# A change to a kernel

A Trainium2 kernel in raw Bass. Each change is traced through the code before it is run; then its result is given, and at the end why.

## The inputs

From the reference program:

~~~python
D_MODEL = 1024
BATCH = 1
SEQ = 1024
DEPTH = 1
DEC_BATCH = 8
DEC_SEQ = 1
PAST_LEN = 2048
PAGE_SIZE = 128
N_HEADS = 8
KV_HEADS = 2
HEADS_PER_GROUP = N_HEADS // KV_HEADS
HEAD_DIM = 64
Q_DIM = N_HEADS * HEAD_DIM
KV_DIM = KV_HEADS * HEAD_DIM
CMP_LEN = 32
CMP_STRIDE = 16
CMP_HID = 2 * HEAD_DIM
SEL_LEN = 64
N_SEL_BLOCKS = 16
WINDOW = 512
Q_BLOCK = 128
GM_GROUPS = 4
GM_CHUNK = 128
GM_DIM = D_MODEL // 2
GM_GROUP_DIM = GM_DIM // GM_GROUPS
D_FF = -(-8 * D_MODEL // (3 * 256)) * 256
PLE_DIM = 256
N_BUCKETS = 32
MAX_DISTANCE = 128
EPS = 1e-6
NEG_INF = -1e30
FORCE_SCORE = 1e6
IN_DIM = Q_DIM + 6 * KV_DIM + 3 * N_HEADS + 2 * GM_DIM + 2 * D_MODEL
kernel_name = 'nsa_gmlp_parallel_hybrid_step'
~~~

The reference program's inputs, by name, type and shape:

~~~text
x_prompt: float32 [1, 1024, 1024]
x_sample: float32 [8, 1, 1024]
cache_cmp_kv: float32 [1, 160, 128, 2, 2, 64]
cache_slc_kv: float32 [1, 160, 128, 2, 2, 64]
state_win_kv: float32 [1, 8, 512, 2, 2, 64]
page_table: int32 [8, 16]
p_prompt: float32 [1, 1, 1024, 256]
p_sample: float32 [1, 8, 1, 256]
rel_bias: float32 [32, 8]
ln_mix_pre: float32 [1, 1024]
w_in: float32 [1, 1024, 4376]
cmp_pe_k: float32 [1, 32, 64]
cmp_w1_k: float32 [1, 2048, 128]
cmp_w2_k: float32 [1, 128, 64]
cmp_pe_v: float32 [1, 32, 64]
cmp_w1_v: float32 [1, 2048, 128]
cmp_w2_v: float32 [1, 128, 64]
gm_ln_g: float32 [1, 512]
gm_ln_b: float32 [1, 512]
gm_ws: float32 [1, 4, 128, 128]
gm_bs: float32 [1, 4, 128]
w_branch_nsa: float32 [1, 512, 1024]
w_branch_gm: float32 [1, 512, 1024]
w_out: float32 [1, 1024, 1024]
ln_mix_post: float32 [1, 1024]
ln_ffn_pre: float32 [1, 1024]
w_ffn_gate: float32 [1, 1024, 2816]
w_ffn_up: float32 [1, 1024, 2816]
w_ffn_down: float32 [1, 2816, 1024]
ln_ffn_post: float32 [1, 1024]
w_ple: float32 [1, 256, 1024]
w_ple_gate: float32 [1, 1024, 1024]
ln_ple_post: float32 [1, 1024]
~~~

## The kernel

This version passes the check below. Parts that the changes do not touch are left out, as marked.

~~~python
import itertools
from contextlib import ExitStack
import concourse.bass as bass
from concourse import mybir
F32 = mybir.dt.float32
F32R = mybir.dt.float32r
I32 = mybir.dt.int32
ALU = mybir.AluOpType
ACT = mybir.ActivationFunctionType
AX = mybir.AxisListType.X
P = 128
D = 1024
# ... lines 13 to 47 left out
class Stage:
# ... lines 49 to 53 left out
    def sems(self, names):
        new = [self.k.nc.alloc_semaphore(f"{self.name}_{n}") for n in names.split()]
        self.mine += new
        return new
# ... lines 58 to 64 left out
def build(nc, g, out, scratch, kept):
    with ExitStack() as ctx:
# ... lines 67 to 96 left out
        k.ident = sb("ident", [P, P])
# ... lines 98 to 112 left out
        k.QZ = sb("QZ", [P, 2, 2, 2, P], F32R)
# ... lines 114 to 179 left out
def load_x(k):
    nc, g = k.nc, k.g
    with Stage(k, "load") as st:
# ... lines 183 to 185 left out
        x_in = st.sems(" ".join(f"x_in_{t}" for t in range(9)))
        gains_turned, gains_out, near_in, repeated, row_done, row_out, pid_done, eye_in, const_in, ones_set, transposed, copied_even, copied_odd, rel_in, rel_sub, pid_in, pid_mul, squared = st.sems(
# ... lines 188 to 202 left out
        def _(sp):
            sp.dma_start(k.ident[:], g["eye"]).then_inc(eye_in, 16)
# ... lines 205 to 216 left out
            sp.dma_start(k.scratch.rearrange("h n -> (h n)").rearrange("(a p x) -> p a x", p=P, x=384),
                         row.unsqueeze(1).to_broadcast([P, H, 384])).then_inc(k.rows_stored, 16)
# ... lines 219 to 221 left out
        def _(act):
            act.dma_start(k.relb[0:32, :], g["rel_bias"]).then_inc(rel_in, 16)
            act.dma_start(far, g["rel_bias"][31:32, :].to_broadcast([32, H])).then_inc(rel_in, 16)
# ... lines 225 to 238 left out
        def _(pe):
            pe.wait_ge(eye_in, 16)
            for t in range(9):
# ... lines 242 to 245 left out
                for c in range(DC):
                    last = nc.tensor.transpose(ps[:, t % 3, c * P:c * P + m], xtok[0:m, t, c * P:(c + 1) * P],
                                               k.ident[0:m, 0:m])
# ... lines 249 to 255 left out
                if t == 6:
                    pe.wait_ge(const_in, 80)
                    pe.wait_ge(pid_mul, 4)
                    nc.tensor.transpose(tb[:, 0, 16:56], rows, k.ident[0:40, 0:40]).then_inc(gains_turned, 1)
        @block.vector
        def _(dve):
# ... lines 262 to 265 left out
            nc.vector.tensor_copy(spread, k.ident[0:16, 0:16].unsqueeze(2).to_broadcast([16, 16, 8])).then_inc(pid_mul, 1)
# ... lines 267 to 270 left out
            nc.vector.tensor_scalar(RB.rearrange("p (r h) -> p r h", h=H), k.relb[:].unsqueeze(1).to_broadcast([33, 16, H]), -1.0, None,
# ... lines 272 to 275 left out
            for t in range(0, 9, 2):
                m = P if t < TT else B
                if t == 4:
                    dve.wait_ge(pid_mul, 3)
                    dve.wait_ge(pid_done, 1)
                    nc.vector.scalar_tensor_tensor(out=k.pid[:], in0=tb[:, 0, 0:B], scalar=8.0, in1=sixteenth_f.to_broadcast([P, B]),
# ... lines 282 to 297 left out
class SquareSum:
    def __init__(self, k, st):
        self.k = k
        self.go, self.squared, self.summed = st.sems("ssq_go ssq_squared ssq_summed")
# ... lines 302 to 314 left out
def norm_stage(k, name, src, residual=None, onto=None, spill=False, known=False):
    nc = k.nc
    with Stage(k, name) as st:
        ps = st.psum("ps", [P, NT, 512])
        squared, summed, mean, inverse, root, scaled, added_pool, added, spilled = st.sems(
# ... lines 320 to 386 left out
class NormSplit:
    def __init__(self, k, st, gain, rstd):
        self.k, self.gain, self.rstd = k, gain, rstd
        self.scaled, self.hi_done, self.lo_done = st.sems("h_scaled h_hi h_lo")
# ... lines 391 to 410 left out
class GainSplit:
    def __init__(self, k, st, gain, src):
        self.k, self.gain, self.src = k, gain, src
        self.hi_done, self.lo_done = st.sems("h_hi h_lo")
# ... lines 415 to 429 left out
def row_spread(k, flat, rs):
    for t in range(9):
        m = P if t < TT else B
        x = k.nc.tensor.transpose(flat[:, t * P:t * P + m], rs[0:m, t:t + 1].to_broadcast([m, P]), k.ident[0:m, 0:m])
    return x
class RowRoot:
    def __init__(self, k, st, name):
        self.k = k
        self.rs = k.tiny[:, 0:9]
        self.cleared, self.mean, self.inverse, self.rooted = st.sems(" ".join(f"{name}_{x}" for x in ("cleared", "mean", "inverse", "rooted")))
# ... lines 440 to 473 left out
def project(k):
    nc, g, out, w = k.nc, k.g, k.out, k.g["w_in"]
    NG = 4
    with Stage(k, "proj") as st:
        acc = st.psum("acc", [P, 2, NT, 512])
        tp = st.psum("tp", [P, 2, 512])
        mm_done, acc_free, acted, tr_done, tp_free, hi_done, split_done, split_half, inverse, rooted, spilled, samples_copied = st.sems(
            "mm_done acc_free acted tr_done tp_free hi_done split_done split_half inverse rooted spilled samples_copied")
        gm_in, w_turned, w_masked, stats, norm, v_ready, biased, gated, smp_t, smp, v_stored = st.sems(
# ... lines 483 to 518 left out
        def _(sp):
            sp.dma_start(k.kept, k.Z[:, 13104:21360]).then_inc(spilled, 16)
            for j, (kind, i) in enumerate(tiles):
# ... lines 522 to 531 left out
                if j == 6:
                    sp.wait_ge(spilled, 16)
                    sp.wait_ge(h.lo_done, DC)
                    sp.dma_start(gb, g["gm_ln_g"].to_broadcast([P, GM])).then_inc(gm_in, 16)
                    sp.dma_start(bb, g["gm_ln_b"].to_broadcast([P, GM])).then_inc(gm_in, 16)
                    sp.dma_start(wraw, g["gm_ws"].rearrange("(g t) s -> t g s", g=NG)).then_inc(gm_in, 16)
                    sp.dma_start(upper, g["upper"]).then_inc(gm_in, 16)
                    sp.dma_start(bs, g["gm_bs"].rearrange("g t -> (g t)").unsqueeze(0).to_broadcast([P, 512])
                                 .rearrange("p (g t) -> p g t", g=NG)).then_inc(gm_in, 16)
                    sp.dma_start(w00, g["gm_ws"].rearrange("(g t) s -> g t s", g=NG)[:, 0, 0].unsqueeze(0).to_broadcast([P, NG]),
# ... lines 542 to 586 left out
        def _(pe):
            def turn(x):
# ... lines 589 to 594 left out
                for q in range(3):
                    pe.wait_ge(tp_free, n + q - 1)
                    bank = (n + q) % 2
                    if q < 2:
                        for t in range(4):
                            last = nc.tensor.transpose(tp[:, bank, t * P:t * P + m], tmp[0:m, (4 * q + t) * P:(4 * q + t + 1) * P],
                                                       k.ident[0:m, 0:m])
                    else:
                        last = nc.tensor.transpose(tp[0:B, bank, 0:m], tmp[0:m, T:N], k.ident[0:m, 0:m])
                    last.then_inc(tr_done, 1)
            def spread():
                pe.wait_ge(rooted, 1)
                for q in range(3):
                    if q == 2:
                        pe.wait_ge(tp_free, 1)
                    if q < 2:
                        for t in range(4):
                            last = nc.tensor.transpose(tp[:, q, t * P:(t + 1) * P], rs[:, 4 * q + t:4 * q + t + 1].to_broadcast([P, P]),
                                                       k.ident[:])
                    else:
                        last = nc.tensor.transpose(tp[:, 0, 0:B], rs[0:B, TT:TT + 1].to_broadcast([B, P]), k.ident[0:B, 0:B])
                    last.then_inc(tr_done, 1)
            for u, x in enumerate(users):
                kind, i = x
                if kind == "gm":
# ... lines 620 to 628 left out
                    if i == 0:
                        for q in range(NG):
                            last = nc.tensor.transpose(tp[:, 1, q * B:(q + 1) * B], k.vtok[0:B, TT, q * P:(q + 1) * P],
                                                       k.ident[0:B, 0:B])
# ... lines 633 to 648 left out
                if x == ("u", 1):
                    pe.wait_ge(gm_in, 96)
                    pe.wait_ge(tp_free, 3 + 3 * len(turned))
                    for q in range(NG):
                        last = nc.tensor.transpose(tp[:, 0, q * P:(q + 1) * P], wraw[:, q, :], k.ident[:])
# ... lines 654 to 705 left out
        def _(dve):
# ... lines 707 to 724 left out
            def mixed(u):
                i = users[u][1]
                dve.wait_ge(mm_done, u + 1)
                nc.vector.tensor_tensor(mix[:, i % 2, :].rearrange("p (c t) -> p c t", c=TT),
                                        acc[:, u % 2].rearrange("p n w -> p (n w)")[:, 0:T].rearrange("p (c t) -> p c t", c=TT),
                                        bs[:, i, :].unsqueeze(1).to_broadcast([P, TT, P]), ALU.add).then_inc(acc_free, 1)
# ... lines 731 to 760 left out
            nc.vector.tensor_tensor(wT, tp[:, 0, :].rearrange("p (g t) -> p g t", g=NG),
                                    upper.unsqueeze(1).to_broadcast([P, NG, P]), ALU.mult).then_inc(w_masked, 1)
# ... lines 763 to 769 left out
            for a, b, m in ((0, TT, P), (TT, 9, B)):
                v = k.vtok[0:m, a:b, :]
                nc.vector.tensor_tensor(v, v, gb[0:m, :].unsqueeze(1).to_broadcast([m, b - a, GM]), ALU.mult).then_inc(stats, 1)
            dve.wait_ge(stats, 30)
            evacuate(at["u", 3])
            nc.vector.tensor_tensor(k.vtok[:, 0:TT, :], k.vtok[:, 0:TT, :], bb.unsqueeze(1).to_broadcast([P, TT, GM]),
# ... lines 776 to 808 left out
def compress(k):
    nc, g = k.nc, k.g
    with Stage(k, "cmp") as st:
# ... lines 812 to 814 left out
        w1_hi, w1_lo, tp_hi, regrouped_k, regrouped_v, w2_in, w2_cleared, pe_copied, tr_done, tp_copied, pre_done, silu_done, kv_done, kv_copied, vc_cleared = st.sems(
# ... lines 816 to 860 left out
        def _(pe):
            def turn(s, i):
                n = rows[s]
                for q in range(4 * i, 4 * i + 4):
# ... lines 865 to 869 left out
                    for j in range(4):
                        f = (j % 2) * 1024 + (2 * (q % 4) + j // 2) * P
                        last = nc.tensor.transpose(tp[:, q % 4, j * P:j * P + n], src[0:n, f:f + P], k.ident[0:n, 0:n])
# ... lines 873 to 995 left out
    out = [(k.sel[0:33, 0:128], oh[:, 0:128]),
           (k.sel[0:33, 128:256].rearrange("q (r p) -> q r p", r=16),
            oh[:, OH_SLC:OH_ALL].rearrange("q (r p) -> q r p", r=16)[:, :, 120:128]),
           (k.sel[0:33, 256:384].rearrange("q (r n) -> q r n", r=4),
            oh[:, OH_WIN:OH_SLC].rearrange("q (r n) -> q r n", r=4)[:, :, 96:128]),
           (k.sel[0:NCS, 384:417], g["overlap"]), (k.sel[0:64, 420:484], g["same_group"]),
           (k.sel[0:24, 484:492], g["head_of"]), (k.sel[0:24, 492:495], g["branch_of"])]
    return out
def gather_past(k, pool, b):
    pool.indirect_dma_start(out=k.past[b], out_offset=None, in_=k.g["cache_slc_kv"],
                            in_offset=bass.IndirectOffsetOnAxis(ap=k.pid[:, b:b + 1], axis=0)).then_inc(k.gathered[b], 16)
def sample_attention(k):
    nc, g = k.nc, k.g
    R = B * H
    with Stage(k, "smp") as st:
        tp = st.psum("tp", [P, 2, 512])
        sc = st.psum("sc", [P, 5, 512])
        misc = st.psum("misc", [P, 512])
        win_in = st.sems(" ".join(f"win_in_{j}" for j in range(4)))
        nb_in, cmp_set, bc_set, edge, keys_hi, keys_lo, keys_lo1, before_in, cleared, placed, qs_placed, q_ready, wide, gate_rows, gp_turned, group_out, scored_cmp, negated, exped_cmp, inverted_cmp, scaled, turned_cmp, turned_out, imp1, imp1_out, imp, imp_out, ranked, spread, mask_out, gates_done, gates_out, new_done, new_out = st.sems(
            "nb_in cmp_set bc_set edge keys_hi keys_lo keys_lo1 before_in cleared placed qs_placed q_ready wide gate_rows gp_turned group_out scored_cmp negated exped_cmp inverted_cmp scaled turned_cmp turned_out "
            "imp1 imp1_out imp imp_out ranked spread mask_out gates_done gates_out new_done new_out")
        win_done, turned, act_copied, dve_copied, self_done, scored, minimum, win_min, exped, selves, totals, pv_done, o_part, o_turned, o_done, zeroed = st.sems(
            "win_done turned act_copied dve_copied self_done scored minimum win_min exped selves totals pv_done o_part o_turned o_done zeroed")
        past = [x.rearrange("p (r f) -> p r f", r=16) for x in k.past]
        GW = k.CW[:].rearrange("p (j r f) -> p j r f", j=4, r=4)
        kT = [k.W[:].rearrange("p a c m -> p (a c m)").rearrange("p (j n) -> p j n", j=4),
              k.E[:, 2304:4352].rearrange("p (j n) -> p j n", j=4)]
        c = k.sel
        ohc, ohs, ohw = c[0:33, 0:128], c[0:33, 128:256].rearrange("q (r p) -> q r p", r=16), c[0:33, 256:384].rearrange(
            "q (r n) -> q r n", r=4)
        OV, G64, head_of, branch_of = c[0:NCS, 384:417], c[0:64, 420:484], c[0:24, 484:492], c[0:24, 492:495]
        e = k.E[:, 4352:5632]
        padded = e[:, 0:1152]
        QM = e[:, 0:256].rearrange("p (b x) -> p b x", b=B)
        LG = e[0:24, 256:512].rearrange("p (b x) -> p b x", b=B)
        SPREAD = e[0:64, 512:768].rearrange("p (b x) -> p b x", b=B)
        SAMPLE = e[0:B, 768:1024].rearrange("p (b x) -> p b x", b=B)
        RBP = e[0:33, 1024:1152].rearrange("p (j x) -> p j x", j=4)
        PCT = e[0:NCS, 1152:1216]
        on = [k.ONr[:, N * i:N * i + 1024] for i in range(4)]
        PA, PB, PW = on[0], on[1], on[2][:, 0:512]
        VR = on[2][:, 512:1024].rearrange("p (i v f) -> p i v f", i=2, v=2)
        PT = on[3][:, 0:640].rearrange("p (c j h) -> p c j h", c=20, j=4)
        GP4 = on[3][0:64, 640:896].rearrange("p (q m) -> p q m", q=4)
        MASK = on[3][:, 640:896].rearrange("p (i n) -> p i n", i=2)
        OH = on[3][:, 896:1024]
        at = [0]
        def room(words, rows=R):
            a = at[0]
            at[0] += words
            return on[0][0:rows, a:a + words]
        QS, relb64 = room(576, P), room(64, 33)
        S, IM, SC, cnt, MQ, MF, quarter, row, nmc, lc, lic, GP = (room(128)[:, 0:NCS], room(33), room(44), room(8), room(8), room(33),
                                                                  room(4), room(3), room(1), room(1), room(1), room(64))
        before = on[1][0:R, 592:856]
        LGR = on[1][0:24, 528:592]
        C1, C2 = (on[1][0:R, 264 * i:264 * i + 264].rearrange("p (j i) -> p j i", j=8) for i in range(2))
        nm, selfs, lay, total, F = (k.tiny[:, a:b] for a, b in ((0, 2), (2, 4), (4, 10), (10, 12), (12, 14)))
        gates = k.tiny2[:, 0:6].rearrange("p (i r) -> p i r", i=2)
        vnew = k.kvtok[0:B, TT, :].rearrange("p (r s f) -> p r s f", r=3, s=2)[:, 1:3, 1, :]
        units = [[(q, j) for pair in ((0,), (1,), (2,), (3,)) for j in pair for q in range(2)] + [(q, j) for q in range(2, 5) for j in range(4)]
                 for i in range(2)]
        units[0] = [(0, 0), (0, 1), (1, 0), (1, 1), (0, 2), (1, 2), (0, 3), (1, 3)] + units[0][8:]
        uses, copier, counts = [], {}, {"act": 0, "dve": 0}
        for i in range(2):
            for q, j in units[i]:
                uses.append(("keys", i, q, j))
            for x in (4, 0, 1, 2, 3):
                uses.append(("p", i, x, 0))
        for n, u in enumerate(uses):
            who = "act" if u[0] == "keys" and (n < 8 or u[3] % 2 == 0) else "dve"
# ... lines 1068 to 1073 stand in the diff
        block = st.block()
        @block.sync
        def _(sp):
            for q in range(4):
                a = (1 + 8 * q) * NSEL
                sp.dma_start(before[16 * q:16 * q + 16], g["before"][:, a:a + 8 * NSEL].to_broadcast([16, 8 * NSEL])).then_inc(before_in, 16)
            for b in range(B):
                if b == 4:
                    sp.wait_ge(pv_done, 1)
                sp.dma_start(GW[:, b % 4], g["state_win_kv"][b, :, :].rearrange("(n r) f -> n r f", r=4)).then_inc(win_in[b % 4], 16)
            sp.wait_ge(k.rows_stored, 16)
            sp.wait_ge(scored, 10)
            shifted = k.scratch.rearrange("h n -> (h n)")[127:127 + P * 3071].rearrange("(i w) -> i w", w=3071)
            for h in range(H):
                sp.dma_start(k.NB[:, h, :], shifted[:, 384 * h:384 * h + 256]).then_inc(nb_in, 16)
            for b in (6, 7):
                sp.wait_ge(k.gathered[b], 16)
            for c in range(4):
                sp.dma_start(k.Q[:, c, 0:T], k.q_spill[:, c, :]).then_inc(k.q_back, 16)
            for spill, x in zip(k.og_spill, (k.OG[:, :, 0:T], k.OG[:, :, T:N])):
                sp.dma_start(x, spill).then_inc(k.og_back, 16)
            sp.wait_ge(nb_in, 16 * H)
        @block.gpsimd
        def _(pool):
            gather_past(k, pool, 5)
            for b in (6, 7):
                pool.wait_ge(pv_done, 1)
                gather_past(k, pool, b)
            for b in range(B):
                pool.wait_ge(k.gathered[b], 16)
            pool.wait_ge(win_done, 2)
            pool.wait_ge(keys_hi, 1)
            nc.gpsimd.tensor_tensor(k.KL[g0_], k.KT[g0_, :, 0:T], k.KH[g0_, 0].bitcast(F32), ALU.subtract).then_inc(keys_lo, 1)
            pool.wait_ge(pv_done, 2)
            nc.gpsimd.memset(k.BC[:, :, 0:48], 0.0).then_inc(bc_set, 1)
            nc.gpsimd.memset(k.BC[:, :, 63:119], -NEG).then_inc(bc_set, 1)
            pool.wait_ge(nb_in, 16 * H)
            nc.gpsimd.tensor_copy(k.BC[:, :, 48:63], k.NB[:, :, 16:256].rearrange("p h (m x) -> p h m x", x=16)[:, :, :, 15]).then_inc(bc_set, 1)
            pool.wait_ge(bc_set, 3)
            pool.wait_ge(keys_lo, 1)
        def tp_bank(pe, u):
            n = uses.index(u)
            if n >= 2:
                wait_copied(pe, uses[n - 2])
            return tp[:, n % 2, :]
        @block.tensor
        def _(pe):
            def keys(i, q, j):
                if q == 0:
                    pe.wait_ge(k.gathered[4 * i + j], 16)
# ... lines 1124 to 1129 stand in the diff
                last.then_inc(turned, 1)
            def scores(i, q):
                for j in range(4):
                    wait_copied(pe, ("keys", i, q, j))
                if i:
                    pe.wait_ge(exped, 3)
                for j in range(4):
                    nc.tensor.matmul(sc[32 * j:32 * j + 32, q, :], QM[:, 4 * i + j, :], kT[q % 2][:, j, :], start=True, stop=False)
                if q < 4:
                    near = sc[:, q, :].rearrange("p (r n) -> p r n", r=4)[:, :, 120:128]
                    last = nc.tensor.matmul(near, RBP, ohs[:, 4 * q:4 * q + 4, :], start=False, stop=True)
                else:
                    near = sc[:, q, :].rearrange("p (r n) -> p r n", r=4)[:, :, 96:128]
                    last = nc.tensor.matmul(near, RBP, ohw, start=False, stop=True)
                last.then_inc(scored, 1)
            def self_scores(i):
                pe.wait_ge(zeroed, 1)
                if i:
                    pe.wait_ge(o_done, 2)
                for kv in range(2):
                    for j in range(4):
                        b = 4 * i + j
                        nc.tensor.matmul(misc[32 * j:32 * j + 32, 384 + kv:385 + kv], QM[:, b, :], k.KT[:, kv, T + b:T + b + 1],
                                         start=True, stop=False)
                    last = nc.tensor.matmul(misc[:, 384 + kv:385 + kv], RBP, ohc[:, NCS:P], start=False, stop=True)
                last.then_inc(self_done, 1)
            def compressed_values(i):
                for j in range(4):
                    b = 4 * i + j
                    nc.tensor.matmul(misc[32 * j:32 * j + H, 256:384], PCT[:, b * H:(b + 1) * H], k.VC[0:NCS, b, :], start=True, stop=True)
# ... lines 1160 to 1165 stand in the diff
                last.then_inc(turned, 1)
            def values(i, x):
                wait_copied(pe, ("p", i, x, 0))
                for y in range(4):
                    for j in range(4):
                        rhs = past[4 * i + j][:, 4 * x + y, P:2 * P] if x < 4 else GW[:, j, y, P:2 * P]
                        a = 0 if x < 4 else P
                        last = nc.tensor.matmul(misc[32 * j:32 * j + H, a:a + P], PT[:, 4 * x + y, j, :], rhs,
                                                start=(x in (0, 4) and y == 0), stop=(x in (3, 4) and y == 3))
                if x == 4:
                    last.then_inc(win_done, 1)
                if x == 3:
                    last.then_inc(pv_done, 1)
            def finish(i):
                compressed_values(i)
                turn_p(i, 4)
                for x in (4, 0, 1, 2, 3):
                    if x != 3:
                        turn_p(i, (x + 1) % 5)
# ... lines 1185 to 1190 stand in the diff
                nc.tensor.matmul(sc[0:R, 2, 0:NCS], QS[:, b * R:(b + 1) * R], k.KC[:, b, 0:NCS], start=(b == 0), stop=False)
            nc.tensor.matmul(sc[0:R, 2, 0:NCS], relb64, ohc[:, 0:NCS], start=False, stop=True).then_inc(scored_cmp, 1)
            pe.wait_ge(wide, 7)
            pe.wait_ge(gate_rows, 2)
            pe.wait_ge(q_ready, 2)
            nc.tensor.matmul(sc[0:R, 3, 0:3], LGR, branch_of, start=True, stop=True)
            for i in range(2):
                last = nc.tensor.matmul(sc[:, 3, 8 + 3 * i:11 + 3 * i], LG[:, 4 * i:4 * i + 4, :], branch_of, start=True, stop=True)
            last.then_inc(gates_done, 1)
            for i in range(2):
                for v in range(2):
                    a = 256 * i + P * v
                    last = nc.tensor.matmul(sc[:, 4, a:a + P], SAMPLE[:, 4 * i:4 * i + 4, :], vnew[:, v, :], start=True, stop=True)
            last.then_inc(new_done, 1)
            nc.tensor.transpose(sc[0:R, 1, 0:R], GP, k.ident[0:R, 0:R]).then_inc(gp_turned, 1)
            keys(0, 0, 0)
            keys(0, 0, 1)
            pe.wait_ge(scaled, 1)
            nc.tensor.transpose(sc[0:NCS, 0, 0:R], S, k.ident[0:R, 0:R]).then_inc(turned_cmp, 1)
            keys(0, 1, 0)
            pe.wait_ge(turned_out, 1)
            pe.wait_ge(gates_out, 2)
            nc.tensor.matmul(sc[0:R, 3, 64:64 + NSEL], PCT, OV, start=True, stop=True).then_inc(imp1, 1)
            pe.wait_ge(imp1_out, 3)
            nc.tensor.matmul(sc[0:R, 2, 0:NSEL], GP, IM, start=True, stop=True)
            for q in range(4):
                last = nc.tensor.matmul(sc[0:R, 2, 36:44], GP4[:, q, :], IM[:, 1 + 8 * q:9 + 8 * q], start=(q == 0), stop=(q == 3))
            last.then_inc(imp, 1)
            keys(0, 1, 1)
            keys(0, 0, 2)
            keys(0, 1, 2)
            self_scores(0)
            pe.wait_ge(ranked, 6)
            pe.wait_ge(group_out, 1)
            for i in range(2):
                last = nc.tensor.matmul(sc[:, 3, P + 32 * i:P + 32 * i + 32], SPREAD[:, 4 * i:4 * i + 4, :], MF[:, 0:32],
                                        start=True, stop=True)
            last.then_inc(spread, 1)
            keys(0, 0, 3)
            keys(0, 1, 3)
            pe.wait_ge(imp_out, 1)
            pe.wait_ge(mask_out, 1)
            pe.wait_ge(new_out, 1)
            for i in range(2):
                if i:
                    for q, j in units[i][0:8]:
                        keys(i, q, j)
                    self_scores(i)
                for q in range(5):
                    scores(i, q)
                    if q < 3:
                        for j in range(4):
                            keys(i, q + 2, j)
                finish(i)
        def copy_keys(eng, copy, done, i, q, j):
            u = ("keys", i, q, j)
            eng.wait_ge(turned, uses.index(u) + 1)
            if 5 * i + q >= 2:
                eng.wait_ge(scored, 5 * i + q - 1)
            if i and q < 2:
                eng.wait_ge(scored, 5)
            copy(kT[q % 2][:, j, :], tp[:, uses.index(u) % 2, :]).then_inc(done, 1)
        @block.scalar
        def _(act):
            def copy(dst, src):
                return nc.scalar.activation(dst, src, ACT.Copy)
            def keys_here(i, some):
                for q, j in some:
                    if copier[("keys", i, q, j)][0] == "act":
                        copy_keys(act, copy, act_copied, i, q, j)
            act.wait_ge(cleared, 2)
            for i in range(2):
                own = slice(i * HD, (i + 1) * HD)
                nc.scalar.activation(QM[own, :, 4 * i:4 * i + 4], k.QS8[own].rearrange("p c b -> p b c"), ACT.Copy,
                                     scale=-1.0).then_inc(q_ready, 1)
            nc.scalar.activation(SAMPLE[:, :, 0:H], k.ident[0:B, 0:B].unsqueeze(2).to_broadcast([B, B, H]), ACT.Copy).then_inc(wide, 1)
            nc.scalar.activation(RBP[:, :, 0:H], k.relb[:].unsqueeze(1).to_broadcast([33, 4, H]), ACT.Copy, scale=-1.0).then_inc(wide, 1)
            act.wait_ge(k.sel_in, 7 * 16)
            own = G64.rearrange("p (m x) -> p m x", x=4)[:, :, 0]
            nc.scalar.activation(GP.rearrange("p (q m) -> p q m", q=4), own.unsqueeze(1).to_broadcast([R, 4, 16]), ACT.Copy).then_inc(wide, 1)
            for q in range(4):
                nc.scalar.activation(GP4[:, q, 16 * q:16 * q + 16], own, ACT.Copy).then_inc(wide, 1)
            act.wait_ge(negated, 1)
            nc.scalar.activation(S, sc[0:R, 2, 0:NCS], ACT.Exp, bias=nmc, accum_out=lc).then_inc(exped_cmp, 1)
            act.wait_ge(new_done, 1)
            nc.scalar.activation(VR, sc[:, 4, :].rearrange("p (i v f) -> p i v f", i=2, v=2), ACT.Copy).then_inc(new_out, 1)
            for i in range(2):
                keys_here(i, units[i])
                act.wait_ge(minimum, 5 * i + 5)
                if i:
                    act.wait_ge(totals, 1)
                    act.wait_ge(o_part, 2)
                    act.wait_ge(turned, 25)
                act.wait_ge(win_min, 2 * i + 2)
                nc.scalar.activation(PW, sc[:, 4, :], ACT.Exp, bias=nm[:, 1:2], scale=-1.0, accum_out=lay[:, 3:4]).then_inc(exped, 1)
                nc.scalar.activation(PA, sc[:, 0:2, :].rearrange("p q n -> p (q n)"), ACT.Exp, bias=nm[:, 0:1], scale=-1.0,
                                     accum_out=lay[:, 0:1]).then_inc(exped, 1)
                nc.scalar.activation(PB, sc[:, 2:4, :].rearrange("p q n -> p (q n)"), ACT.Exp, bias=nm[:, 0:1], scale=-1.0,
                                     accum_out=lay[:, 1:2]).then_inc(exped, 1)
                for r in range(2):
                    nc.scalar.activation(lay[:, 2 + 3 * r:3 + 3 * r], selfs[:, r:r + 1], ACT.Exp, bias=nm[:, r:r + 1],
                                         scale=-1.0).then_inc(selves, 1)
            act.wait_ge(scored, 10)
            for to in (g0_, g1_):
                nc.scalar.activation(k.KH[to, 0], k.KT[g0_, :, 0:T], ACT.Copy).then_inc(keys_hi, 1)
            act.wait_ge(win_done, 2)
            for to in (g1_, g0_):
                nc.scalar.activation(k.KH[to, 1], k.KT[g1_, :, 0:T], ACT.Copy).then_inc(keys_hi, 1)
            act.wait_ge(keys_hi, 4)
        @block.vector
        def _(dve):
            nc.vector.memset(QS, 0.0).then_inc(qs_placed, 1)
            nc.vector.tensor_copy(relb64.rearrange("p (b h) -> p b h", b=B), k.relb[:].unsqueeze(1).to_broadcast([33, B, H])).then_inc(qs_placed, 1)
            dve.wait_ge(qs_placed, 2)
            for i in range(2):
                own = slice(i * HD, (i + 1) * HD)
                nc.vector.tensor_copy(QS[own].rearrange("p (b x) -> p b x", b=B)[:, :, 4 * i:4 * i + 4],
                                      k.QS8[own].rearrange("p c b -> p b c")).then_inc(qs_placed, 1)
            nc.vector.memset(padded, 0.0).then_inc(cleared, 1)
            nc.vector.memset(GP4, 0.0).then_inc(cleared, 1)
            dve.wait_ge(k.sel_in, 7 * 16)
            dve.wait_ge(cleared, 2)
            heads = k.gfm[:].unsqueeze(2).to_broadcast([24, B, H]), head_of.unsqueeze(1).to_broadcast([24, B, H])
            nc.vector.tensor_tensor(LG[:, :, 0:H], heads[0], heads[1], ALU.mult).then_inc(gate_rows, 1)
            nc.vector.tensor_tensor(LGR.rearrange("p (b h) -> p b h", b=B), heads[0], heads[1], ALU.mult).then_inc(gate_rows, 1)
            for x in (IM[:, 0:1], IM[:, 31:33]):
                nc.vector.memset(x, FORCE / 4).then_inc(imp1_out, 1)
            nc.vector.memset(MF[:, 0:1], 0.0).then_inc(zeroed, 1)
            nc.vector.memset(misc[:, 0:384], 0.0).then_inc(zeroed, 1)
            nc.vector.memset(lay[:, 4:5], 0.0).then_inc(zeroed, 1)
            nc.vector.tensor_reduce(quarter, k.ident[0:R, 0:R].rearrange("p (q m) -> p q m", q=4), AX, ALU.add).then_inc(placed, 1)
            dve.wait_ge(scored_cmp, 1)
            nc.vector.tensor_reduce(nmc, sc[0:R, 2, 0:NCS], AX, ALU.max, negate=True).then_inc(negated, 1)
            dve.wait_ge(gates_done, 1)
            nc.vector.tensor_copy(gates, sc[:, 3, 8:14].rearrange("p (i r) -> p i r", i=2)).then_inc(gates_out, 1)
            nc.vector.tensor_copy(row, sc[0:R, 3, 0:3]).then_inc(gates_out, 1)
            dve.wait_ge(gp_turned, 1)
            dve.wait_ge(cleared, 2)
            nc.vector.tensor_copy(SPREAD[:, :, 0:H], sc[0:R, 1, 0:R].rearrange("p (b h) -> p b h", b=B)).then_inc(group_out, 1)
            dve.wait_ge(exped_cmp, 1)
            nc.vector.reciprocal(lic, lc).then_inc(inverted_cmp, 1)
            dve.wait_ge(inverted_cmp, 1)
            nc.vector.tensor_scalar(S, S, lic, None, ALU.mult).then_inc(scaled, 1)
            dve.wait_ge(turned_cmp, 1)
            nc.vector.tensor_copy(PCT, sc[0:NCS, 0, 0:R]).then_inc(turned_out, 1)
            dve.wait_ge(imp1, 1)
            nc.vector.tensor_copy(IM[:, 1:31], sc[0:R, 3, 65:95]).then_inc(imp1_out, 1)
            dve.wait_ge(imp, 1)
            nc.vector.tensor_copy(SC, sc[0:R, 2, 0:44]).then_inc(imp_out, 1)
            dve.wait_ge(imp_out, 1)
            one = SC[:, 0:NSEL].unsqueeze(1).to_broadcast([R, 8, NSEL])
            other = SC[:, 36:44].unsqueeze(2).to_broadcast([R, 8, NSEL])
            nc.vector.tensor_tensor(C1, one, other, ALU.is_gt).then_inc(ranked, 1)
            nc.vector.tensor_tensor(C2, one, other, ALU.is_equal).then_inc(ranked, 1)
            dve.wait_ge(ranked, 2)
            dve.wait_ge(before_in, 64)
            nc.vector.tensor_tensor(C2, C2, before.rearrange("p (j i) -> p j i", j=8), ALU.mult).then_inc(ranked, 1)
            dve.wait_ge(ranked, 3)
            nc.vector.tensor_tensor(C1, C1, C2, ALU.add).then_inc(ranked, 1)
            dve.wait_ge(ranked, 4)
            nc.vector.tensor_reduce(cnt, C1, AX, ALU.add).then_inc(placed, 1)
            dve.wait_ge(placed, 2)
            nc.vector.tensor_scalar(MQ, cnt, float(TOPK) - 0.5, -NEG, ALU.is_ge, ALU.mult).then_inc(ranked, 1)
            dve.wait_ge(ranked, 5)
            dve.wait_ge(zeroed, 3)
            nc.vector.tensor_tensor(MF[:, 1:33].rearrange("p (q j) -> p q j", q=4), MQ.unsqueeze(1).to_broadcast([R, 4, 8]),
                                    quarter.unsqueeze(2).to_broadcast([R, 4, 8]), ALU.mult).then_inc(ranked, 1)
            dve.wait_ge(spread, 1)
            nc.vector.tensor_copy(MASK.rearrange("p i (j y) -> p (i j) y", y=4),
                                  sc[:, 3, P:P + 64].unsqueeze(2).to_broadcast([P, 64, 4])).then_inc(mask_out, 1)
            dve.wait_ge(mask_out, 1)
            def keys_here(i, some):
                for q, j in some:
                    if copier[("keys", i, q, j)][0] == "dve":
                        copy_keys(dve, nc.vector.tensor_copy, dve_copied, i, q, j)
            def attention_constants():
                nc.vector.memset(k.KCS[:, :, NCP:HD].bitcast(F32), 0.0).then_inc(cmp_set, 1)
                for to in (g0_, g1_):
                    nc.vector.tensor_copy(k.KCS[to, 0, 0:NCP], k.KC[g0_, 8, 0:NCP]).then_inc(cmp_set, 1)
                    nc.vector.tensor_copy(k.KCS[to, 1, 0:NCP], k.KC[g1_, 8, 0:NCP]).then_inc(cmp_set, 1)
                dve.wait_ge(cmp_set, 5)
                for x, own in enumerate((g0_, g1_)):
                    nc.vector.tensor_tensor(k.KCS[own, 2, 0:NCP], k.KC[own, 8, 0:NCP], k.KCS[own, x, 0:NCP].bitcast(F32),
                                            ALU.subtract).then_inc(cmp_set, 1)
                dve.wait_ge(k.att_in, 32)
                first = k.gtok[:, 0, :].rearrange("p (h r) -> p h r", r=3)[:, :, 0]
                nc.vector.tensor_scalar(first, first, k.tiny2[:, 6:7], None, ALU.mult).then_inc(edge, 1)
                nc.vector.tensor_scalar(k.WM[:], k.WM[:], -1.0, None, ALU.mult).then_inc(edge, 1)
            def selected_minimum(i, q):
                dve.wait_ge(scored, 5 * i + q + 1)
                dve.wait_ge(minimum, 5 * i + q + 1)
                x = sc[:, q, :].rearrange("p (r n) -> p r n", r=4)
# ... lines 1383 to 1388 stand in the diff
                if i:
                    dve.wait_ge(selves, 2)
                nc.vector.tensor_copy(selfs, misc[:, 384:386]).then_inc(minimum, 1)
                for q in range(5):
                    if q < 3:
                        keys_here(i, units[i][8 + 4 * q:12 + 4 * q])
                    if q < 4:
                        selected_minimum(i, q)
                dve.wait_ge(scored, 5 * i + 5)
                nc.vector.tensor_reduce(nm[:, 1:2], sc[:, 4, :], AX, ALU.min).then_inc(win_min, 1)
                dve.wait_ge(win_min, 2 * i + 1)
                nc.vector.tensor_tensor(nm[:, 1:2], nm[:, 1:2], selfs[:, 1:2], ALU.min).then_inc(win_min, 1)
                for x in (4, 0, 1, 2, 3):
                    u = ("p", i, x, 0)
                    dve.wait_ge(turned, uses.index(u) + 1)
                    nc.vector.tensor_copy(PT[:, 4 * x:4 * x + 4], tp[:, uses.index(u) % 2, :]
                                          .rearrange("p (c j h) -> p c j h", c=4, j=4)[:, :, :, 0:H]).then_inc(dve_copied, 1)
                dve.wait_ge(exped, 3 * i + 3)
                dve.wait_ge(selves, 2 * i + 2)
                nc.vector.tensor_reduce(total, lay.rearrange("p (r x) -> p r x", r=2), AX, ALU.add).then_inc(totals, 1)
                dve.wait_ge(totals, 3 * i + 1)
                nc.vector.reciprocal(F, total).then_inc(totals, 1)
                dve.wait_ge(totals, 3 * i + 2)
                nc.vector.tensor_tensor(F, F, gates[:, i, 1:3], ALU.mult).then_inc(totals, 1)
                dve.wait_ge(totals, 3 * i + 3)
                if i:
                    dve.wait_ge(keys_hi, 3)
                    nc.vector.tensor_tensor(k.KL[g1_], k.KT[g1_, :, 0:T], k.KH[g1_, 1].bitcast(F32), ALU.subtract).then_inc(keys_lo1, 1)
                dve.wait_ge(new_out, 1)
                dve.wait_ge(pv_done, i + 1)
                a, b_ = VR[:, i, 0, :], VR[:, i, 1, :]
                nc.vector.scalar_tensor_tensor(out=a, in0=a, scalar=lay[:, 2:3], in1=misc[:, 0:P], op0=ALU.mult, op1=ALU.add).then_inc(o_part, 1)
                nc.vector.scalar_tensor_tensor(out=b_, in0=b_, scalar=lay[:, 5:6], in1=misc[:, P:2 * P], op0=ALU.mult, op1=ALU.add).then_inc(o_part, 1)
                nc.vector.tensor_scalar(OH, misc[:, 2 * P:3 * P], gates[:, i, 0:1], None, ALU.mult).then_inc(o_part, 1)
                dve.wait_ge(o_part, 5 * i + 3)
                nc.vector.scalar_tensor_tensor(out=OH, in0=a, scalar=F[:, 0:1], in1=OH, op0=ALU.mult, op1=ALU.add).then_inc(o_part, 1)
                dve.wait_ge(o_part, 5 * i + 4)
                nc.vector.scalar_tensor_tensor(out=OH, in0=b_, scalar=F[:, 1:2], in1=OH, op0=ALU.mult, op1=ALU.add).then_inc(o_part, 1)
                dve.wait_ge(o_turned, i + 1)
                for gr in range(2):
                    h0 = slice(gr * HD, (gr + 1) * HD)
                    nc.vector.tensor_copy(k.ON[h0, :, T + 4 * i:T + 4 * i + 4],
                                          misc[h0, 0:P].rearrange("p (j x) -> p x j", j=4)[:, 4 * gr:4 * gr + 4, :]).then_inc(o_done, 1)
                if i == 0:
                    attention_constants()
            dve.wait_ge(keys_lo1, 1)
            dve.wait_ge(cmp_set, 7)
            dve.wait_ge(edge, 2)
            dve.wait_ge(o_done, 4)
            dve.wait_ge(gates_out, 2)
            dve.wait_ge(group_out, 1)
def prompt_attention(k):
    nc = k.nc
    S = 8 * TT
    with Stage(k, "att") as st:
        sS = st.psum("slc", [P, 1024])
        sW = st.psum("win", [P, 1024])
        tp = st.psum("tp", [P, 3, 512])
        op = st.psum("op", [P, 512])
        q_hi, q_ready, scored_s, scored_w, biased, neg_s, neg_w, exp_s, exp_w, factor_s, factor_w, p_ready, pt_done, act_copied, dve_copied, pv_done, o_copied, cleared, x_back = st.sems(
            "q_hi q_ready scored_s scored_w biased neg_s neg_w exp_s exp_w factor_s factor_w p_ready pt_done act_copied dve_copied pv_done o_copied cleared x_back")
        xr = k.X[:].rearrange("p c t -> p (c t)")
        PR = [k.Hr[:, 0:1792], k.Hr[:, 1792:3584], xr[:, 5920:7712]]
        flat = [xr[:, 4128:5920], k.Hr[:, 3584:5376], k.Hr[:, 5376:7168]]
        QT = k.QT
        small = k.tiny
        nm = [small[:, 0:3], small[:, 3:6]]
        l = [small[:, 6:9], small[:, 9:12], small[:, 12:15]]
        li = [k.tiny2[:, 0:3], k.tiny2[:, 3:6]]
        lo = [k.tiny2[:, 6:7], k.tiny2[:, 7:8]]
        plan, ng, g0, copier = [], [], [], []
        counts = {"act": 0, "dve": 0}
# ... lines 1461 to 1485 left out
        def evacuate(s, q):
            m = min(4, len(blocks(s)) - 4 * q)
            bank = (g0[s] + q) % 3
            return turned_group(s, q, m), tp[:, bank, 0:m * P].rearrange("p (j n) -> p j n", n=P)
# ... lines 1490 to 1503 left out
        def _(pe):
            def queries(s):
                _, c, gr, _ = plan[s]
                return k.QT[:, (s // 4) % 2, (s // 2) % 2, gr, :], k.QZ[:, (s // 4) % 2, (s // 2) % 2, gr, :]
# ... lines 1508 to 1537 left out
            def turns(s):
                t, c, gr, wb = plan[s]
                cols = blocks(s)
                for q in range(ng[s]):
# ... lines 1542 to 1547 left out
                    for j, a in enumerate(cols[4 * q:4 * q + 4]):
                        last = nc.tensor.transpose(tp[:, g % 3, j * P:(j + 1) * P], PR[s % 3][:, a:a + P], k.ident[:])
# ... lines 1550 to 1631 left out
        def _(dve):
            def queries(i):
# ... lines 1634 to 1640 left out
                for gr in range(2):
# ... lines 1642 to 1646 left out
                    nc.vector.tensor_copy(k.QZ[own, i % 2, :, gr, :], QT[own, i % 2, :, gr, :].bitcast(F32)).then_inc(q_ready, 1)
# ... lines 1648 to 1713 left out
            nc.vector.memset(k.QZ[:].bitcast(F32), 0.0).then_inc(cleared, 1)
# ... lines 1715 to 1730 left out
def merge(k):
    nc, g, w = k.nc, k.g, k.g["w_in"]
    with Stage(k, "merge") as st:
        acc = st.psum("acc", [P, 2, NT, 512])
        gates_done, branch_done, scaled, sig, gated, merged, hi_done, split_half, split_done, bw_hi, bw_done, b_hi, b_lo = st.sems(
# ... lines 1736 to 1861 left out
def out_projection(k):
    nc, g = k.nc, k.g
    with Stage(k, "out") as st:
        acc = st.psum("acc", [P, 2, NT, 512])
        mm_done, acc_free, hi_done, split_done, m_hi, m_lo, x_back = st.sems(
# ... lines 1867 to 1925 left out
def ffn(k):
    nc, g = k.nc, k.g
    with Stage(k, "ffn") as st:
        acc = st.psum("acc", [P, 8, 512])
        gate_done, up_done, silu_done, gated, scaled, rescaled, spread, mixed, x_new, squared2, summed2, r_copied, spilled, zeroed = st.sems(
            "gate_done up_done silu_done gated scaled rescaled spread mixed x_new squared2 summed2 r_copied spilled zeroed")
        h_hi, h_lo, c_hi, c_split, eaten, scaled_x, t_sum, t_hi, b_hi, built, stored, x_back = st.sems(
            "h_hi h_lo c_hi c_split eaten scaled_x t_sum t_hi b_hi built stored x_back")
        w_hi, w_lo, w_sum, product, copied, taken, d_hi, d_split, half_done, acc_free, a_hi, a_lo, slot_ok = st.sems(
            "w_hi w_lo w_sum product copied taken d_hi d_split half_done acc_free a_hi a_lo slot_ok")
        w_in = st.sems("w_in_11 w_in_12 w_in_21 w_in_22")
        d_in = st.sems("d_in_0 d_in_1")
        raw_in = st.sems("raw_first raw_rest raw_staged raw_17 raw_18 raw_19 raw_20 raw_21")
# ... lines 1939 to 2111 left out
        def _(pe):
# ... lines 2113 to 2167 left out
            nc.tensor.matmul(mean[1], k.ident[:], zeros, start=True, stop=False)
# ... lines 2169 to 2186 left out
            nc.tensor.matmul(mean[1], k.ident[:], zeros, start=False, stop=True).then_inc(roots[1].mean, 1)
# ... lines 2188 to 2190 left out
            for t in range(9):
                m = P if t < TT else B
                to = flat2[:, t * P:t * P + m] if t < TT else flat2s
                last = nc.tensor.transpose(to, roots[1].rs[0:m, t:t + 1].to_broadcast([m, P]), k.ident[0:m, 0:m])
# ... lines 2195 to 2518 left out
def ple(k):
    nc, g = k.nc, k.g
    with Stage(k, "ple") as st:
# ... lines 2522 to 2524 left out
        p_in, e_in, tr_done, tr_copied, gate_done, e_done, e_copied, sig, gated, hi_done, split_done, spread, r_copied, mixed, x_new, x_hi, x_lo, scaled = st.sems(
# ... lines 2526 to 2531 left out
        zeroed, squared7, gained, x_turned, x_copied, y_turned, summed, stores = st.sems(
# ... lines 2533 to 2563 left out
        def _(pe):
            row_sums(k, acc[:, 0, 0, 0:9], k.ssq).then_inc(root.mean, 1)
            pe.wait_ge(p_in, 32)
            for n in range(2):
                for t in range(4):
                    last = nc.tensor.transpose(tp[:, n, t * P:(t + 1) * P], ptok[:, 4 * n + t, 0:P], k.ident[:])
# ... lines 2570 to 2572 left out
            for n in range(2, 6):
                q = n % 3
                pe.wait_ge(tr_copied, n - 1)
                if q < 2:
                    for t in range(4):
                        last = nc.tensor.transpose(tp[:, n % 2, t * P:(t + 1) * P], ptok[:, 4 * q + t, P:2 * P], k.ident[:])
                else:
                    c = n // 3
                    last = nc.tensor.transpose(tp[:, n % 2, 0:B], ptok[0:B, TT, c * P:(c + 1) * P], k.ident[0:B, 0:B])
# ... lines 2582 to 2608 left out
            def turn(to, src, t, done):
                m = P if t < TT else B
                for c in range(DC):
                    last = nc.tensor.transpose(to[0:m, c * P:(c + 1) * P], src[:, c, t * P:t * P + m], k.ident[:])
# ... lines 2613 to 2615 left out
            nc.tensor.matmul(mean, k.ident[:], zeros, start=True, stop=False)
# ... lines 2617 to 2625 left out
            nc.tensor.matmul(mean, k.ident[:], zeros, start=False, stop=True).then_inc(end.mean, 1)
# ... lines 2627 to 2806 left out
~~~

## The check

Each version is built for the chip and then run in the instruction-level simulator with its race detector on. The run must end, and the outputs must be finite and agree with the reference within bounds. A version can fail by a data race, a semaphore race, a deadlock, NaN or inf, wrong values, a read of memory that it has not written, or a refusal by the build. The simulator fills memory that was never written with NaN and refuses most reads of bytes that still belong to an earlier tile.

## Change 1, to the kernel above

~~~diff
--- before.py
+++ after.py
@@ -1068,6 +1068,8 @@
             counts[who] += 1
             copier[u] = (who, counts[who])
         copied = {"act": act_copied, "dve": dve_copied}
+        (dense_in,) = st.sems("dense_in")
+        dense = k.QZ[:].rearrange("p a b c m -> p (a b c m)")
         def wait_copied(eng, u):
             eng.wait_ge(copied[copier[u][0]], copier[u][1])
         g0_, g1_ = slice(0, HD), slice(HD, P)
@@ -1124,6 +1126,7 @@
                 if q == 4:
                     pe.wait_ge(win_in[j], 16 * i + 16)
                 bank = tp_bank(pe, ("keys", i, q, j))
+                nc.tensor.matmul(bank, dense[:, 0:P], dense[:, 512:1024], start=True, stop=True)
                 for x in range(4):
                     src = past[4 * i + j][:, 4 * q + x, 0:P] if q < 4 else GW[:, j, x, 0:P]
                     last = nc.tensor.transpose(bank[:, x * P:(x + 1) * P], src, k.ident[:])
@@ -1160,6 +1163,7 @@
             def turn_p(i, x):
                 pe.wait_ge(exped, 3 * i + (2, 2, 3, 3, 1)[x])
                 bank = tp_bank(pe, ("p", i, x, 0))
+                nc.tensor.matmul(bank, dense[:, 0:P], dense[:, 512:1024], start=True, stop=True)
                 src = (PA, PA, PB, PB, PW)[x][:, (0, 512, 0, 512, 0)[x]:]
                 for y in range(4):
                     last = nc.tensor.transpose(bank[:, y * P:(y + 1) * P], src[:, y * P:(y + 1) * P], k.ident[:])
@@ -1185,6 +1189,7 @@
                     values(i, x)
                 pe.wait_ge(o_part, 5 * i + 5)
                 nc.tensor.transpose(misc[:, 0:P], OH, k.ident[:]).then_inc(o_turned, 1)
+            pe.wait_ge(dense_in, 1)
             pe.wait_ge(k.sel_in, 7 * 16)
             pe.wait_ge(qs_placed, 4)
             for b in range(B):
@@ -1383,6 +1388,7 @@
                 mask = MASK[:, i, :].unsqueeze(1).to_broadcast([P, 4, P])
                 nc.vector.tensor_tensor_reduce(out=x, in0=x, in1=mask, scale=1.0, scalar=nm[:, 0:1] if q else selfs[:, 0:1],
                                                op0=ALU.add, op1=ALU.min, accum_out=nm[:, 0:1]).then_inc(minimum, 1)
+            nc.vector.tensor_copy(dense.rearrange("p (r m) -> p r m", r=8), k.ident[:].unsqueeze(1).to_broadcast([P, 8, P])).then_inc(dense_in, 1)
             for i in range(2):
                 keys_here(i, units[i][0:8])
                 dve.wait_ge(self_done, i + 1)
~~~

### Trace

1. The hunks, in order.
   - Hunk 1: allocates one semaphore `dense_in` and names `dense`, a flat view of `k.QZ` (`[P, 2, 2, 2, P]`, F32R).
   - Hunk 2: in `keys`, adds a matmul into the `tp` bank before the four transposes, reading `dense[:, 0:P]` and `dense[:, 512:1024]`.
   - Hunk 3: adds the same matmul in `turn_p`.
   - Hunk 4: puts `pe.wait_ge(dense_in, 1)` at the head of the PE body, after the nested function definitions.
   - Hunk 5: adds a Vector `tensor_copy` of `k.ident`, repeated 8 times, into `dense`, incrementing `dense_in`, just before the Vector's `for i in range(2):`.

2. Shapes. QZ holds 2·2·2·128 = 1024 F32R words per partition. `"p a b c m -> p (a b c m)"` gives [128, 1024]. `r=8` gives [128, 8, 128], and the source `k.ident[:].unsqueeze(1).to_broadcast([P, 8, P])` matches. Stationary operand is 128 columns, moving operand 512, output one `tp` bank of 512 fp32, which is 2 KiB and one bank. Each later transpose covers 128 columns of the same bank, four of them covering all 512 when every `src` is 128 wide, so the dense product would be overwritten before the copy waiting on `turned` sees it. Nothing illegal shows here.

3. Does the added matmul hit a bank still being read? `bank = tp_bank(...)` comes first, and it calls `wait_copied(pe, uses[n - 2])` for n ≥ 2, so the previous reader of that bank has finished. The matmul follows that line. Closed.

4. Who writes `dense` before PE reads it? Only the Vector copy of hunk 5, in the printed lines of this stage. The order is to come from `dense_in`: one increment, waited for at 1. Only one instruction raises it, so there is no ambiguity over which increment satisfies the wait. What remains is whether both sides can reach their lines.

5. Position of the PE wait. It stands at the indentation of the body of `_(pe)`, after `finish` ends with `.then_inc(o_turned, 1)`. The definitions `keys`, `scores`, `turn_p`, `finish` issue nothing when defined. So the first PE instructions of the stage in the printed lines are `pe.wait_ge(dense_in, 1)`, `pe.wait_ge(k.sel_in, 7 * 16)`, `pe.wait_ge(qs_placed, 4)`. Before it PE has incremented none of this stage's semaphores.

6. Position of the increment. It follows the definition of `selected_minimum` at the indentation of the `_(dve)` body, not inside that function. Walking the Vector queue from its start:
   - `memset(QS)`, `relb64` copy, `wait_ge(qs_placed, 2)` are fed by the Vector itself and pass.
   - `wait_ge(k.sel_in, 7 * 16)` and `wait_ge(cleared, 2)` do not need this PE work as far as printed.
   - LG, LGR, IM, MF, `misc`, `lay` and `quarter` writes go through.
   - `dve.wait_ge(scored_cmp, 1)` is next.

7. Who raises `scored_cmp`? Only `nc.tensor.matmul(sc[0:R, 2, 0:NCS], relb64, ohc[:, 0:NCS], start=False, stop=True).then_inc(scored_cmp, 1)`, on PE, after the loop over `b`, and therefore after `pe.wait_ge(dense_in, 1)`. PE waits for 1 on `dense_in`, whose value is 0; the Vector waits for 1 on `scored_cmp`, whose value is 0.

8. Could anything break that circle? The copy into `dense` sits behind further PE-fed waits too: `gates_done`, `gp_turned`, `turned_cmp`, `imp1`, `imp`, `spread`. All are raised by PE after the new wait. The Trainium skill describes the Vector queue as strict FIFO, so the copy cannot pass the wait in front of it. On PE, the only reordering it describes is weight loads pulled ahead of matmuls, which completes no matmul and raises no `scored_cmp`. Raw semaphores here are not rearranged by any scheduler.

9. The rest. ScalarE would stall at `act.wait_ge(negated, 1)`, fed by the Vector after `scored_cmp`; gpsimd at `pv_done`; sync at `pv_done` for `b == 4`. All are consequences. Whether `k.QZ` carries live data elsewhere is not settled by the omitted lines, though `prompt_attention` clears it with a memset afterwards. The run does not reach that point.

10. Weighing: operand shapes and bank reuse are sound, and no build refusal is visible. The cycle PE → `dense_in` → Vector → `scored_cmp` → PE holds on every schedule, from the first PE instruction printed for this stage, before any new matmul is issued. The forecast is that the run will hang.

Verdict before the run: it deadlocks (chance of passing: 2 in 100).

### Result

The version deadlocked.

~~~text
DeadlockException: Deadlock detected!
simulate(): machine quiescent with 19 timeline(s) still parked — deadlock:
  core 0 I-4387: parked on SemWait { wait: SyncWait { sync_type: semaphore, id: 173, ant_name: Some("smp_pv_done"), wait_mode: sem_ge_imm, wait_value: Some(1), wait_reg: None }, receive_overhead_ns: 0 }
  core 0 I-4417: parked on SemWait { wait: SyncWait { sync_type: semaphore, id: 173, ant_name: Some("smp_pv_done"), wait_mode: sem_ge_imm, wait_value: Some(1), wait_reg: None }, receive_overhead_ns: 8 }
  core 0 I-4445: parked on SemWait { wait: SyncWait { sync_type: semaphore, id: 178, ant_name: Some("smp_dense_in"), wait_mode: sem_ge_imm, wait_value: Some(1), wait_reg: None }, receive_overhead_ns: 12 }
  core 0 I-5122: parked on SemWait { wait: SyncWait { sync_type: semaphore, id: 145, ant_name: Some("smp_negated"), wait_mode: sem_ge_imm, wait_value: Some(1), wait_reg: None }, receive_overhead_ns: 8 }
[cut]
~~~

## Trying a fix

Step 7 found it: I-4445 is the PE parked on `smp_dense_in` for 1. I-5122 (`smp_negated`) and I-4387 and I-4417 (`smp_pv_done`) follow; the Vector's line is cut. Hunk 5 places the copy too late; a repair must issue it before `dve.wait_ge(scored_cmp, 1)`.

~~~diff
--- before.py
+++ after.py
@@ -1305,4 +1305,5 @@
         @block.vector
         def _(dve):
+            nc.vector.tensor_copy(dense.rearrange("p (r m) -> p r m", r=8), k.ident[:].unsqueeze(1).to_broadcast([P, 8, P])).then_inc(dense_in, 1)
             nc.vector.memset(QS, 0.0).then_inc(qs_placed, 1)
             nc.vector.tensor_copy(relb64.rearrange("p (b h) -> p b h", b=B), k.relb[:].unsqueeze(1).to_broadcast([33, B, H])).then_inc(qs_placed, 1)
@@ -1389,5 +1390,4 @@
                 nc.vector.tensor_tensor_reduce(out=x, in0=x, in1=mask, scale=1.0, scalar=nm[:, 0:1] if q else selfs[:, 0:1],
                                                op0=ALU.add, op1=ALU.min, accum_out=nm[:, 0:1]).then_inc(minimum, 1)
-            nc.vector.tensor_copy(dense.rearrange("p (r m) -> p r m", r=8), k.ident[:].unsqueeze(1).to_broadcast([P, 8, P])).then_inc(dense_in, 1)
             for i in range(2):
                 keys_here(i, units[i][0:8])
~~~

The copy becomes the first Vector instruction of the stage and waits for nothing, so `dense_in` reaches 1 before either engine needs the other. The count stays one increment against one wait, and no memory is added. The copy now overwrites `k.QZ` earlier; its only other printed uses are in `prompt_attention`, which clears it first. A left-out alias of that storage, or a fault in the added matmuls that the hang hid, is the remaining risk, and it looks small. Chance of passing: 88 in 100.

The patched version passed the check.

The passing run confirms that the early copy ends the cycle and that its overwrite of `k.QZ` did no harm in the simulator; the patched version was not run on a chip. The patch cures the fault and keeps every part of the change. "A repair must issue it before" is too strong: the copy could follow that wait if the TensorE wait moved down to just before `keys(0, 0, 0)` and the copy still stood before `dve.wait_ge(turned_cmp, 1)`. "Which clears it first" rests partly on left-out lines.

## Why change 1 failed

The deciding rule is in-order issue per engine: the Trainium skill's PSUM page gives the Vector queue as strict FIFO, and its overview page gives each engine its own instruction stream, synchronised only through semaphores. Before the change, the printed Vector increments that TensorE's opening waits needed, those of `qs_placed`, stood ahead of every Vector wait fed by TensorE. By that rule a chip would hang as well (not run).

The trace in hindsight. The forecast was right. Steps 5 to 7 decided it, and they hold. The run bears out step 9 for ScalarE and for two queues on `pv_done`. Recounted: 2·2·2·128 = 1024 words, 512 fp32 in a 2 KiB bank, one increment against a wait of 1. Step 6's remark on `k.sel_in` and step 9's doubt about live data in `k.QZ` rested on left-out lines; the patched version, which writes the same buffer and passes, settles the second for the simulator.

To carry over. When a change adds a wait to one engine's queue, walk the producing engine's queue from its start to the increment, and check that no wait on the way is fed, directly or through other engines, by work behind the new wait.
